# A change to a kernel

A Trainium2 kernel in raw Bass. Each change is traced through the code before it is run; then its result is given, and at the end why.

## The inputs

From the reference program:

~~~python
D_MODEL = 1024
BATCH = 1
SEQ = 512
DEPTH = 1
CHUNK = 64
N_MIXERS = 3
N_LAYERS_A = len(range(0, DEPTH, N_MIXERS))
N_LAYERS_B = len(range(1, DEPTH, N_MIXERS))
N_LAYERS_C = len(range(2, DEPTH, N_MIXERS))
RMS_EPS = 1e-6
D_FF = 4 * D_MODEL
CONV_W = 4
GDN_DK = 128
GDN_DV = 128
GDN_HEADS = D_MODEL // GDN_DK
GDN_QK = GDN_HEADS * GDN_DK
GDN_V = GDN_HEADS * GDN_DV
GDN_CONV_CH = 2 * GDN_QK + GDN_V
GDN_IN = GDN_CONV_CH + GDN_V + 2 * GDN_HEADS
S5_GROUP = 16
S5_GROUPS = D_MODEL // S5_GROUP
S5_STATE = 64
M2_INNER = 2 * D_MODEL
M2_HEAD_DIM = 64
M2_HEADS = M2_INNER // M2_HEAD_DIM
M2_GROUPS = 8
M2_HPG = M2_HEADS // M2_GROUPS
M2_STATE = 128
M2_BC = M2_GROUPS * M2_STATE
M2_CONV_CH = M2_INNER + 2 * M2_BC
M2_IN = M2_INNER + M2_CONV_CH + M2_HEADS
HEAD_DIM = 64
CONV_HEADS = 4
ATTN_HEADS = 8
SGU_HEADS = 4
CONV_W_2 = CONV_HEADS * HEAD_DIM
ATTN_W = ATTN_HEADS * HEAD_DIM
SGU_W = SGU_HEADS * HEAD_DIM
D_MIX = CONV_W_2 + ATTN_W + SGU_W
CONV_WIDTH = 3
def setup_inputs(seed=0):
    out = dict(first_inputs(seed))
    for name, value in second_inputs(seed + 1).items():
        if name != "x":
            out[name + "_2"] = value
    return out
def setup_inputs(seed=0):
    import zlib
    import numpy as np
    out = dict(_drawn_inputs(seed))
    spreads = {}
    factors = {'norm_mlp_g': 2.73,
     'gdn_o_norm_g': 3.709,
     'q_norm_g_2': 5.472,
     'k_norm_g_2': 7.43,
     'sgu_norm_g_2': 6.456,
     'sgu_b_2': 4.743,
     'norm3_g_2': 35.703}
    for name, (base, spread) in spreads.items():
        noise = np.random.default_rng([zlib.crc32(name.encode()), seed]).standard_normal(out[name].shape)
        drawn = base * np.exp(spread * noise) if base else spread * noise
        out[name] = __import__('jax').numpy.asarray(drawn.astype(out[name].dtype))
    for name, factor in factors.items():
        out[name] = (out[name] * factor).astype(out[name].dtype)
    return out
~~~

## The kernel

This version passes the check below. Parts that the changes do not touch are left out, as marked.

~~~python
from contextlib import ExitStack
import numpy as np
import concourse.bass as bass
from concourse import mybir
ACT = mybir.ActivationFunctionType
ALU = mybir.AluOpType
F32 = mybir.dt.float32
F32R = mybir.dt.float32r
P = 128
T = 512
D = 1024
KT = D // P
H = 8
C = T // P
# ... lines 15 to 17 left out
PAIRS = 4
TAPS = 4
HD = 64
TAPS2 = 3
LN_EXP = "natural_log_exp_and_others"
NEG = -1e30
# ... lines 24 to 36 left out
                      ("sgu_g", 2), ("a_log", 8), ("dt_b", 8)):
    PC[_name] = (_n, _n + _width)
    _n += _width
NPAR = _n
# ... lines 41 to 47 stand in the diff
            const, reg, per = const + reg * per, 0, 0
        assert per % 4 == 0
        self.const, self.reg, self.per = const, reg, per
    def plus(self, n):
# ... lines 52 to 58 left out
def build(nc, a, out):
    ctx = ExitStack()
    with ctx:
        def sb(name, shape, dt=F32):
            return ctx.enter_context(nc.sbuf_tensor(name, shape, dt))
        def bank(name):
            return ctx.enter_context(nc.psum_tensor(name, [P, T], F32))
        def sem(name):
            return ctx.enter_context(nc.semaphore(name))
        h = sb("h", [P, KT, T])
        xh, xl = sb("xh", [P, KT, T], F32R), sb("xl", [P, KT, T], F32R)
        yh, yl = sb("yh", [P, KT, T], F32R), sb("yl", [P, KT, T], F32R)
# ... lines 71 to 73 left out
        cst = sb("cst", [P, CST])
        keep = sb("kept", [P, 3 * P])
        par = sb("par", [P, NPAR + KT + 1])
        xpad = sb("xpad", [P, T + 4])
        work = sb("work", [P, 29 * T])
        ident, ones, tri = keep[:, 0:P], keep[:, P:2 * P], keep[:, 2 * P:3 * P]
        def W(n, m=1):
            return work[:, n * T:(n + m) * T]
        def ch(ap, c):
            return ap[:, c * P:(c + 1) * P]
# ... lines 84 to 108 left out
        Ti, TT, Xs, kb, kd, vb = W(16), W(17), W(18), W(19), W(20), W(21)
        nw, qd, vn, eg, osq, yb = W(22), W(23), W(24), W(25), W(26), W(27)
        S = W(28)[:, 0:P]
        tabs = W(28)[:, 128:288]
        tab5 = tabs.rearrange("p (x h) -> p x h", h=H)
        tcur = W(28)[:, 288:308]
        cwc = W(28)[:, 308:320]
        small = W(28)[:, 320:512]
# ... lines 117 to 119 left out
        ps = [bank(f"ps{n}") for n in range(6)]
        proj = nc.dram_tensor("proj", (P, KT, T), F32, kind="Internal").ap()
# ... lines 122 to 148 left out
        tt0_d, id_d = sem("tt_pairs"), sem("tt_identity")
        x_sq = sem("x_square_sums")
        s_keep = sem("kept_in")
        y_free = sem("yh_read")
# ... lines 153 to 161 stand in the diff
                                             sem("qk2_normed"))
        cv, y_hi, y_lo = sem("conv2_steps"), sem("y2_hi"), sem("y2_lo")
        gelu_d, sg_sq, sg_sum, sg_ln, sg_rs, sg_n, sg_tr, sg_w, sg_mm, sg_b, sg_y = (
            sem("gelu_done"), sem("sgu_squared"), sem("sgu_sums"), sem("sgu_ln"), sem("sgu_rstd"), sem("sgu_normed"),
            sem("sgu_transposed"), sem("sgu_masked"), sem("sgu_mm"), sem("sgu_biased"), sem("sgu_y"))
        p_in, p_hi, p_lo, ple_mm, ple_cp = sem("p_in"), sem("p_hi"), sem("p_lo"), sem("ple_tiles"), sem("ple_copied")
        pp_out, pp_in = [sem("proj_out0"), sem("proj_out1")], sem("proj_in")
        gate_s, gate_p, h_final = sem("gate_sigmoid"), sem("gated"), sem("h_final")
# ... lines 170 to 177 stand in the diff
        ph, pl = yh[:, 0:2, :], yl[:, 0:2, :]
        praw = W(12, 2).rearrange("p (k t) -> p k t", k=2)
        stage = [W(8, 4), W(12, 4)]
        pp = W(4, 8)
        pp3 = pp.rearrange("p (k t) -> p k t", t=T)
        gz = [W(14), W(15)]
        vtok, sgy = [W(12), W(13)], [W(14), W(15)]
        sg_cp = [sem("sgu_v_copied0"), sem("sgu_v_copied1")]
        def zps(n, kb, at, w):
# ... lines 187 to 197 stand in the diff
        def load_unit(sp, n, b):
            if not isinstance(n, int) or n >= 2:
                sp.wait_ge(lo_done, n - 1)
            sp.dma_start(raw[b][:].unsqueeze(1), a["weights"][:, bass.ds(n, 1), :]).then_inc(w_in[b], 16)
# ... lines 202 to 211 left out
        def split_hi(act, u):
# ... lines 213 to 215 left out
            nc.scalar.activation(slot(u)[0][:], raw[u.const % 2][:], ACT.Copy).then_inc(hi_done, 1)
        def split_lo(dve, u):
# ... lines 218 to 220 left out
            hi, lo = slot(u)
            nc.vector.tensor_tensor(lo[:], raw[u.const % 2][:], hi[:].bitcast(F32), ALU.subtract).then_inc(lo_done, 1)
# ... lines 223 to 226 left out
        def unit_steps(pe, u, mh, ml, gate=None, order=range(KT), freed=None):
            b, (whi, wlo), dst = u.const % 2, slot(u), accumulator(u)
            pe.wait_ge(lo_done, u.number(1))
            if not u.known_below(2) and dst is acc[b]:
                beside = u.per == 0 and u.const in (U_OUT1 + 6, U_OUT1 + 7)
                pe.wait_ge(evac[b], u.half(-2 if beside else 0))
            for n, k in enumerate(order):
                if gate is not None:
                    gate(k)
                hi, lo = ch(whi, k), ch(wlo, k)
# ... lines 237 to 248 left out
        def _(sp):
# ... lines 250 to 256 left out
            sp.dma_start(W(21)[:, 0:P], a["w_ab"]).then_inc(s_wab, 16)
            load_unit(sp, 1, 1)
            sp.dma_start(cst[:, 0:6 * HD], a["levels"]).then_inc(s_cst, 16)
            load_units(sp, 2, U_OUT1 + 4)
            sp.wait_ge(xs_d, H * 6)
            sp.dma_start(cst[:], a["cst2"]).then_inc(s_cst, 16)
# ... lines 263 to 275 left out
        def pe_gate_steps(pe):
            def mm():
                pe.wait_ge(g_dve, 1)
                for k in range(KT):
                    hi, lo = wh[3][:, k * 16:(k + 1) * 16], wl[3][:, k * 16:(k + 1) * 16]
# ... lines 281 to 293 left out
            def row():
                pe.wait_ge(g_dve, 8)
                nc.tensor.transpose(ps[4][0:64, 0:P], tabs[:, 0:64], ident).then_inc(g_pe, 1)
# ... lines 297 to 317 left out
        def pe_head_steps(pe, i, project):
            b = i - 1
            past = not isinstance(i, int) or i > 1
# ... lines 321 to 406 left out
            def os(c):
                def step():
# ... lines 409 to 412 left out
                    if c < C - 1:
                        nc.tensor.matmul(ps[4][:, 0:P], ch(kd, c), ch(vn, c), start=True, stop=True).then_inc(su_d, 1)
# ... lines 415 to 453 left out
        def pe_gdn(pe, i, head, project, out_steps=None):
# ... lines 455 to 490 left out
            if project:
                for _ in todo:
                    pass
        def pe_mlp(pe, base, g, x0, first, freed=None):
# ... lines 495 to 503 left out
            for n in range(KT):
# ... lines 505 to 509 left out
                run_unit(pe, u, yh, yl, gate, freed=freed if n == KT - 1 else None)
        def hid_count(base, g):
            return (0 if base == U_FF1 else FF_GROUPS * KT) + g * KT
        def rstd_mm(pe, sums):
            pe.wait_ge(accs_t, sums)
            nc.tensor.matmul(ps[0][:], ones, accb, start=True, stop=True).then_inc(rs_mm, 1)
        accb, rstd = W(27), W(28)
        yl_done = sem("hidden_split")
        hid_sq, hid_h = sem("hidden_squared"), sem("hidden_hi")
        def pe_pair_steps(pe, i):
            b = i - 1
            past = not isinstance(i, int) or i > 1
            def vtok():
# ... lines 523 to 525 left out
                for c in range(C):
                    last = nc.tensor.transpose(ch(ps[5], c), ch(vr, c), ident)
                last.then_inc(vt_mm, 1)
            def scores():
                pe.wait_ge(qk_n, i * 2)
# ... lines 531 to 561 stand in the diff
                pe.wait_ge(vt_d, i)
                if past:
                    pe.wait_ge(al_d, b)
                for kb, (_, _, at) in enumerate(ZAT):
                    for n in range(2):
# ... lines 567 to 573 stand in the diff
                pe.wait_ge(qk_ln, i * 2)
                pe.wait_ge(vt_d, i)
            nc.tensor.matmul(ps[n][:], blk, (qs, ks)[n], start=True, stop=True).then_inc(qk_sum, 1)
        def pe_proj(pe, n):
# ... lines 578 to 583 left out
            for m in range(4):
                for k in range(2):
                    hi, lo = ch(wh[u % 4], k * 4 + m), ch(wl[u % 4], k * 4 + m)
                    nc.tensor.matmul(ps[2 + m][:], hi, ph[:, k, :], start=(k == 0), stop=False)
# ... lines 588 to 595 stand in the diff
                pe.wait_ge(s_cst, 32)
                def gate(k):
                    pe.wait_ge(xl_done, 2 * KT + k + 1)
                pe_proj(pe, 0)
# ... lines 600 to 610 left out
                pe.wait_ge(tri_d, 2)
# ... lines 612 to 616 left out
            for at, step in enumerate(pe_pair_steps(pe, i)):
                step()
                for _ in range(ATT_FILL[at]):
                    next(todo)
                    done += 1
                    if normed and done in QK_AT:
                        pe_qk_sum(pe, i, QK_AT.index(done))
            for _ in todo:
                pass
        def pe_conv_sgu(pe):
            for t in range(2):
                pe.wait_ge(sg_sq, t + 1)
                nc.tensor.matmul(ps[5 - t][:], blk, (qs, ks)[t], start=True, stop=True).then_inc(sg_sum, 1)
            run_unit(pe, Unit(U_CONV + 4), xh, xl)
            for t in range(2):
                pe.wait_ge(sg_n, t + 1)
                for c in range(C):
                    last = nc.tensor.transpose(ch(ps[t], c), ch((qn, kn)[t], c), ident)
# ... lines 635 to 638 left out
            pe.wait_ge(al_d, PAIRS)
# ... lines 640 to 650 left out
        def mixed_gate(k):
            if k < 2:
                nc.tensor.wait_ge(y_lo, (1, 4)[k])
            elif k == 2:
                nc.tensor.wait_ge(al_d, PAIRS)
# ... lines 656 to 665 left out
        def _(pe):
# ... lines 667 to 699 left out
        def act_rstd(act, n, src, dst, scale):
            act.wait_ge(rs_mm, n)
            nc.scalar.activation(dst, src, ACT.Ln, scale=scale, bias=EPS).then_inc(lnd, 1)
            act.wait_ge(lnd, n)
            nc.scalar.activation(dst, dst, ACT.Exp, scale=-0.5).then_inc(rst, 1)
        def act_gate_steps(act):
            def s1():
                act.wait_ge(g_dve, 4)
                nc.scalar.activation(small[:, 64:96], small[:, 0:32], ACT.Abs).then_inc(g_act, 1)
                act.wait_ge(g_act, 2)
                nc.scalar.activation(small[:, 64:96], small[:, 64:96], ACT.Exp, scale=-1.0).then_inc(g_act, 1)
                act.wait_ge(g_act, 3)
                nc.scalar.activation(small[:, 64:96], small[:, 64:96], ACT.Ln, bias=1.0).then_inc(g_act, 1)
                nc.scalar.activation(small[:, 128:160], small[:, 32:64], ACT.Exp, scale=-1.0).then_inc(g_act, 1)
                nc.scalar.activation(small[:, 160:168], par[:, PC["a_log"][0]:PC["a_log"][1]], ACT.Exp).then_inc(g_act, 1)
            def s2():
                act.wait_ge(g_dve, 8)
                nc.scalar.activation(tabs[:, 64:96], tabs[:, 0:32], ACT.Exp).then_inc(g_act, 1)
                nc.scalar.activation(tabs[:, 96:160], tabs[:, 96:160], ACT.Exp).then_inc(g_act, 1)
            def s3():
                act.wait_ge(g_dve, 10)
                act.dma_start(rows.rearrange("s c h t -> (s c h) t"), W(23)[0:64, 0:P]).then_inc(g_dma, 16)
# ... lines 722 to 729 left out
        def act_decay(act, h):
# ... lines 731 to 738 left out
            nc.scalar.activation(dec, dec, ACT.Exp, scale=-1.0).then_inc(dec_d, 1)
        def act_knorm(act, h):
# ... lines 741 to 743 left out
            nc.scalar.activation(sqk, kap, ACT.Ln).then_inc(lnk_d, 1)
            act.wait_ge(lnk_d, h + 1)
            nc.scalar.activation(sqk, sqk, ACT.Exp, scale=0.5).then_inc(sk_d, 1)
        def act_onorm(act, i):
            act.wait_ge(oss_d, i)
            nc.scalar.activation(osq, ps[4][:], ACT.Ln, scale=1.0 / P, bias=EPS * EPS * P).then_inc(oln, 1)
            act.wait_ge(oln, i)
            nc.scalar.activation(osq, osq, ACT.Exp, scale=-0.5).then_inc(ors, 1)
        def act_gdn(act, i, head, project):
            b = i - 1
            past = not isinstance(i, int) or i > 1
            def xcopy():
                act.wait_ge(x_d, b * 6 + 6)
                act.wait_ge(tx_d, b * 6 + 5)
                nc.scalar.activation(Xs[HD:, 0:C * HD], ps[0][HD:, 0:C * HD], ACT.Copy).then_inc(xs_d, 1)
            def first_tap(n):
# ... lines 760 to 770 left out
                nc.scalar.activation(buf, xpad[:, 3:3 + T], ACT.Copy, scale=cwc[:, tap:tap + 1]).then_inc(tap3_d, 1)
            def vn_copy(c):
# ... lines 773 to 775 left out
                nc.scalar.activation(ch(vn, c), ch(ps[3], c), ACT.Copy, scale=rhoc[:, c:c + 1]).then_inc(vn_d, 1)
# ... lines 777 to 779 left out
            if not head:
# ... lines 781 to 797 left out
                nc.scalar.activation(eg, grow, ACT.Exp).then_inc(eg_d, 1)
# ... lines 799 to 821 left out
            nc.scalar.activation(sq, qc, ACT.Square, scale=EPS ** 0.5 * P).then_inc(qsq_d, 1)
# ... lines 823 to 850 left out
            if project:
                act.wait_ge(qd_d, i)
                nc.scalar.activation(eg, grow, ACT.Exp).then_inc(eg_d, 1)
# ... lines 854 to 876 left out
        def act_yh(act, i):
            act.wait_ge(yb_d, i)
            nc.scalar.activation(yh[:, bass.ds(i - 1, 1), :], yb.unsqueeze(1), ACT.Copy).then_inc(yh_d, 1)
        def act_nw(act, i):
# ... lines 881 to 883 left out
            nc.scalar.activation(nw[:, P:], ps[1][:, P:], ACT.Copy, scale=-1.0).then_inc(nw_d, 1)
# ... lines 885 to 890 left out
        def act_norm_tile(act, m, b, half, gname):
# ... lines 892 to 894 left out
            nc.scalar.activation(xh[:, m, :], h[:, m, :], ACT.Copy, scale=pc(gname, m)).then_inc(xh_done, 1)
            if n > KT:
                act.wait_ge(accs_t, n - KT)
            nc.scalar.activation(W(26), h[:, m, :], ACT.Square).then_inc(sqs, 1)
            if gname == "fn_g":
                if m > 0:
                    act.wait_ge(sums2, m)
                nc.scalar.activation(sq2, h[:, m, :], ACT.Square, scale=pc("fin_g", m)).then_inc(sqs2, 1)
        def act_mlp(act, base, g, first, last, gname):
            for n in range(KT):
# ... lines 905 to 914 left out
                nc.scalar.activation(yh[:, n, :], hs, ACT.Copy).then_inc(hid_h, 1)
            for n in range(KT):
# ... lines 917 to 919 left out
                if last and base == U_FF1 and n == KT - 1:
                    act.wait_ge(p_in, 16)
                    act.wait_ge(y_free, 1)
                    nc.scalar.activation(ph, praw, ACT.Copy).then_inc(p_hi, 1)
                if last:
                    act_norm_tile(act, n, u.const % 2, u.half(1), gname)
        hr, hs = W(24), W(25)
        def act_rsqrt(act, buf, src, scale, summed, summed_n, ln_sem, rs_sem, n):
            act.wait_ge(summed, summed_n)
            nc.scalar.activation(buf, src, ACT.Ln, scale=scale, bias=EPS).then_inc(ln_sem, 1)
            act.wait_ge(ln_sem, n)
            nc.scalar.activation(buf, buf, ACT.Exp, scale=-0.5).then_inc(rs_sem, 1)
        def act_proj(act, n):
# ... lines 933 to 936 left out
            for m in range(4):
# ... lines 938 to 941 left out
                nc.scalar.activation(ch5(stage[n], m), ps[2 + m][:], ACT.Copy).then_inc(ple_cp if m < 3 else evac[u % 2], 1)
            act.wait_ge(ple_cp, 3 * n + 3)
            act.wait_ge(evac[u % 2], u // 2 + 1)
            act.dma_start(proj[:, 4 * n:4 * n + 4, :], stage[n].rearrange("p (k t) -> p k t", t=T)).then_inc(pp_out[n], 16)
        def act_att(act, i, head, project):
            b = i - 1
            past = not isinstance(i, int) or i > 1
            normed = not (isinstance(i, int) and i == PAIRS)
            def hi(n):
# ... lines 951 to 977 stand in the diff
                act.wait_ge(evac[u.const % 2], u.half(1))
                if head:
                    act.wait_ge(qk_n, i * 2)
                nc.scalar.activation((qs, ks)[n], (qr, kr)[n], ACT.Square).then_inc(qk_sq, 1)
            def rsqrt(n):
                act_rsqrt(act, (qs, ks)[n], ps[n][:], 1.0 / HD, qk_sum, i * 2 + n + 1, qk_ln, qk_rs, i * 2 + n + 1)
            if not head:
# ... lines 985 to 987 left out
                hi(0)
                act_rsqrt(act, r1, r1, 1.0 / D, scale_d, 2, ln2, rs2, 2)
                hi(1)
                square(0)
                square(1)
                hi(2)
                rsqrt(0)
                rsqrt(1)
# ... lines 996 to 1003 stand in the diff
            if past:
# ... lines 1005 to 1018 stand in the diff
            if normed:
                rsqrt(1)
        def act_conv_sgu(act):
# ... lines 1022 to 1030 left out
            for t in range(2):
                act_rsqrt(act, (qs, ks)[t], ps[5 - t][:], 1.0 / HD, sg_sum, t + 1, sg_ln, sg_rs, t + 1)
            act.wait_ge(cv, 5)
            nc.scalar.activation(yh[:, 0, :], qr, ACT.Copy).then_inc(y_hi, 1)
            act.wait_ge(sg_tr, 1)
            nc.scalar.activation(vtok[0], ps[0][:], ACT.Copy).then_inc(sg_cp[0], 1)
            split_hi(act, Unit(U_CONV + 7))
            for t in range(2):
                act.wait_ge(sg_y, t + 1)
                nc.scalar.activation(yh[:, 6 + t, :], sgy[t], ACT.Copy).then_inc(y_hi, 1)
            act.wait_ge(cv, 10)
            nc.scalar.activation(yh[:, 1, :], kr, ACT.Copy).then_inc(y_hi, 1)
# ... lines 1043 to 1051 left out
        def _(act):
# ... lines 1053 to 1055 left out
            for k in range(KT):
                if k % 2 == 0:
                    act.wait_ge(s_x[k // 2], 16)
                nc.scalar.activation(xh[:, k, :], h[:, k, :], ACT.Copy, scale=pc("mix_g", k)).then_inc(xh_done, 1)
            act.wait_ge(s_wab, 16)
            nc.scalar.activation(wh[3][:, 0:P], W(21)[:, 0:P], ACT.Copy).then_inc(g_act, 1)
            split_hi(act, Unit(1))
            for k in range(KT):
                nc.scalar.activation(W(11 + k), h[:, k, :], ACT.Square).then_inc(sqs, 1)
# ... lines 1065 to 1095 left out
        def dve_gate_steps(dve):
            def s1():
                dve.wait_ge(g_pe, 1)
                nc.vector.tensor_tensor(W(22)[0:16, :], ps[1][0:16, :], xrstd[0:16, :], ALU.mult).then_inc(g_dve, 1)
            def s2a():
# ... lines 1101 to 1103 left out
                nc.vector.tensor_tensor(small[:, 0:32].rearrange("p (c h) -> p c h", c=C), src[:, 0], dtb,
                                        ALU.add).then_inc(g_dve, 1)
                nc.vector.tensor_copy(small[:, 32:64].rearrange("p (c h) -> p c h", c=C), src[:, 1]).then_inc(g_dve, 1)
            def s2b():
                dve.wait_ge(g_act, 6)
                nc.vector.scalar_tensor_tensor(out=small[:, 64:96], in0=small[:, 0:32], scalar=0.0, in1=small[:, 64:96],
                                               op0=ALU.max, op1=ALU.add).then_inc(g_sp, 1)
# ... lines 1111 to 1115 left out
                nc.vector.tensor_scalar(small[:, 128:160], small[:, 128:160], 1.0, None, ALU.add).then_inc(g_sp, 1)
                dve.wait_ge(g_sp, 2)
                nc.vector.reciprocal(tabs[:, 32:64], small[:, 128:160]).then_inc(g_dve, 1)
            def s2c():
# ... lines 1120 to 1124 left out
                nc.vector.tensor_tensor(tabs[:, 96:128], tabs[:, 128:160], tabs[:, 0:32], ALU.subtract).then_inc(g_dve, 1)
            def s3():
# ... lines 1127 to 1130 left out
                nc.vector.tensor_copy(W(23)[0:64, 0:P], ps[4][0:64, 0:P]).then_inc(g_dve, 1)
            return s1, s2a, s2b, s2c, s3
        g_sp = sem("gate_dve_inner")
        def dve_gdn(dve, i, head, project):
            b = i - 1
            past = not isinstance(i, int) or i > 1
            def take(n):
# ... lines 1138 to 1143 left out
                nc.vector.tensor_tensor(xpad[:, 3:3 + T], acc[u.const % 2][:], xrstd, ALU.mult).then_inc(evac[u.const % 2], 1)
# ... lines 1145 to 1150 left out
            def conv_steps(n):
# ... lines 1152 to 1156 left out
                for j in (2, 1, 0):
                    if j < 2:
                        dve.wait_ge(conv_st, i * 9 + 3 * n + 2 - j)
                    nc.vector.scalar_tensor_tensor(out=buf, in0=xpad[:, j:j + T], scalar=tap(j), in1=buf,
                                                   op0=ALU.mult, op1=ALU.add).then_inc(conv_st, 1)
# ... lines 1162 to 1165 left out
            def upd(n):
# ... lines 1167 to 1172 left out
                if n < 5:
                    nc.vector.tensor_tensor(chunk_halves(Ti, n, 0), packed(ps[1], n), chunk_halves(Ti, n, 0),
                                            ALU.add).then_inc(t_d, 1)
# ... lines 1176 to 1190 left out
            def next_tables():
                dve.wait_ge(conv_st, i * 9)
                nc.vector.tensor_copy(cwc.unsqueeze(2), cwall[:, :, bass.ds(i, 1)]).then_inc(cwc_d, 1)
                if head:
                    dve.wait_ge(ua_d, i)
                nc.vector.tensor_copy(tcg.unsqueeze(2), tab5[:, 0:C, bass.ds(i, 1)]).then_inc(tcg_d, 1)
# ... lines 1197 to 1202 left out
            def next_knorm():
                dve.wait_ge(ksq_d, i + 1)
                nc.vector.tensor_reduce(kap, c3(Xs), mybir.AxisListType.X, ALU.add).then_inc(kap_d, 1)
                dve.wait_ge(kap_d, i * 3 + 1)
                nc.vector.tensor_scalar(kap, kap, EPS, None, ALU.add).then_inc(kap_d, 1)
# ... lines 1208 to 1217 left out
            def next_pairs():
# ... lines 1219 to 1223 left out
                nc.vector.tensor_tensor(odd, odd, eye, ALU.add).then_inc(tt0_d, 1)
# ... lines 1225 to 1227 left out
            if not head:
# ... lines 1229 to 1241 left out
                nc.vector.tensor_copy(tcg.unsqueeze(2), tab5[:, 0:C, bass.ds(i, 1)]).then_inc(tcg_d, 1)
# ... lines 1243 to 1260 left out
            nc.vector.tensor_copy(tcur.unsqueeze(2), tab5[:, :, bass.ds(b, 1)]).then_inc(tcur_d, 1)
# ... lines 1262 to 1327 left out
            def state(c):
# ... lines 1329 to 1331 left out
                else:
                    dve.wait_ge(s_d, b * 3 + c)
                    nc.vector.scalar_tensor_tensor(out=S, in0=S, scalar=tc(4, c), in1=ps[4][:, 0:P],
                                                   op0=ALU.mult, op1=ALU.add).then_inc(s_d, 1)
# ... lines 1336 to 1347 left out
        def dve_osum(dve, i):
            dve.wait_ge(osq_d, i)
            dve.wait_ge(qsq_d, i)
            nc.vector.tensor_tensor(osq, osq, sq, ALU.add).then_inc(osum_d, 1)
# ... lines 1352 to 1359 left out
        def dve_yl(dve, i):
            b = i - 1
            dve.wait_ge(yh_d, i)
            nc.vector.tensor_tensor(yl[:, bass.ds(b, 1), :], yb.unsqueeze(1),
                                    yh[:, bass.ds(b, 1), :].bitcast(F32), ALU.subtract).then_inc(yl_d, 1)
# ... lines 1365 to 1369 left out
        def dve_stream_add(dve, m, u):
            b = u.const % 2
            dve.wait_ge(unit_done, u.number(1))
            nc.vector.tensor_tensor(h[:, m, :], accumulator(u)[:], h[:, m, :], ALU.add).then_inc(evac[b], 1)
        def dve_stream_norm(dve, m, gname):
# ... lines 1375 to 1377 left out
            nc.vector.scalar_tensor_tensor(out=xl[:, m, :], in0=h[:, m, :], scalar=pc(gname, m),
                                           in1=xh[:, m, :].bitcast(F32), op0=ALU.mult, op1=ALU.subtract).then_inc(xl_done, 1)
# ... lines 1380 to 1386 left out
            if gname == "fn_g":
# ... lines 1388 to 1390 left out
                else:
                    dve.wait_ge(sums2, m)
                    ins = nc.vector.tensor_tensor(sum2, sum2, sq2, ALU.add)
                ins.then_inc(sums2, 1)
        def dve_mlp(dve, base, g, first, last, gname):
            for n in range(KT):
# ... lines 1397 to 1408 left out
                nc.vector.tensor_tensor(yl[:, n, :], hs, yh[:, n, :].bitcast(F32), ALU.subtract).then_inc(yl_done, 1)
            for n in range(KT):
# ... lines 1411 to 1413 left out
                if last and base == U_FF1 and n == KT - 1:
                    dve.wait_ge(p_hi, 1)
                    nc.vector.tensor_tensor(pl, praw, ph.bitcast(F32), ALU.subtract).then_inc(p_lo, 1)
# ... lines 1417 to 1421 left out
        def dve_att(dve, i, head, project):
            b = i - 1
            past = not isinstance(i, int) or i > 1
# ... lines 1425 to 1441 stand in the diff
                    dve.wait_ge(z_d, i)
                nc.vector.scalar_tensor_tensor(out=(qn, kn)[n], in0=(qr, kr)[n], scalar=pc(("q_g8", "k_g")[n]),
                                               in1=(qs, ks)[n], op0=ALU.mult, op1=ALU.mult).then_inc(qk_n, 1)
            def gating():
# ... lines 1446 to 1449 left out
                else:
                    dst = uv.rearrange("p (j t) -> p j t", t=T)[:, bass.ds(i, 1), :]
                    nc.vector.tensor_tensor(dst, acc[u.const % 2][:].unsqueeze(1), tscale.unsqueeze(1), ALU.mult)\
                      .then_inc(evac[u.const % 2], 1)
            if not head:
# ... lines 1455 to 1473 left out
                dve.wait_ge(pp_out[0], 16)
                gating()
                for m in range(KT):
                    nc.vector.scalar_tensor_tensor(out=h[:, m, :], in0=h[:, m, :], scalar=pc("fin_g", m), in1=rf,
# ... lines 1478 to 1489 stand in the diff
            dve_take(dve, i, 2, vr if normed else conv_in[2])
            if not normed:
                dve_conv(dve, 0)
            lo(3)
            if normed:
                normal(1)
                gating()
# ... lines 1497 to 1508 stand in the diff
            last = U_CONV + 3 * t + 2
            for u in (last - 1, last):
                dve.wait_ge(evac[u % 2], u // 2 + 1)
            nc.vector.tensor_tensor(xpad[:, 3:3 + T], ci, hi_, ALU.mult).then_inc(cv, 1)
            dve.wait_ge(cv, 5 * t + 1)
            nc.vector.tensor_scalar(dst, xpad[:, 3:3 + T], pc("conv2_w", 3 * t + 2), None, ALU.mult).then_inc(cv, 1)
            for n, j in enumerate((1, 0)):
                dve.wait_ge(cv, 5 * t + 2 + n)
                nc.vector.scalar_tensor_tensor(out=dst, in0=xpad[:, 1 + j:1 + j + T], scalar=pc("conv2_w", 3 * t + j),
                                               in1=dst, op0=ALU.mult, op1=ALU.add).then_inc(cv, 1)
            dve.wait_ge(cv, 5 * t + 4)
            nc.vector.tensor_tensor(dst, dst, bi, ALU.mult).then_inc(cv, 1)
        def dve_conv_sgu(dve):
            def y_low(n, k, src):
                dve.wait_ge(y_hi, n + 1)
                nc.vector.tensor_tensor(yl[:, k, :], src, yh[:, k, :].bitcast(F32), ALU.subtract).then_inc(y_lo, 1)
            def gate(t):
                dve.wait_ge(sg_mm, t + 1)
                bias = bsT[:, t * P:(t + 1) * P].unsqueeze(1).broadcast_to([P, C, P])
                nc.vector.tensor_tensor(c3(sgy[t]), c3(ps[2 + t][:]), bias, ALU.add).then_inc(sg_b, 1)
# ... lines 1529 to 1531 left out
            nc.vector.tensor_tensor(c3(wsT), c3(wsT), over_chunks(tri), ALU.mult).then_inc(sg_w, 1)
            split_lo(dve, Unit(U_CONV + 6))
            for t in range(2):
                dve.wait_ge(sg_rs, t + 1)
                nc.vector.scalar_tensor_tensor(out=(qn, kn)[t], in0=ch5(uv, 2 + t), scalar=pc("sgu_g", t),
# ... lines 1537 to 1540 left out
            nc.vector.tensor_copy(vtok[1], ps[1][:]).then_inc(sg_cp[1], 1)
# ... lines 1542 to 1549 left out
        def dve_final(dve):
            def finish(n):
# ... lines 1552 to 1554 left out
                nc.vector.tensor_tensor(h[:, n, :], h[:, n, :], gz[n % 2], ALU.add).then_inc(h_final, 1)
# ... lines 1556 to 1565 left out
        def _(dve):
# ... lines 1567 to 1569 left out
            for k in range(KT):
                dve.wait_ge(xh_done, k + 1)
                nc.vector.scalar_tensor_tensor(out=xl[:, k, :], in0=h[:, k, :], scalar=pc("mix_g", k),
                                               in1=xh[:, k, :].bitcast(F32), op0=ALU.mult, op1=ALU.subtract).then_inc(xl_done, 1)
            dve.wait_ge(g_act, 1)
            nc.vector.tensor_tensor(wl[3][:, 0:P], W(21)[:, 0:P], wh[3][:, 0:P].bitcast(F32), ALU.subtract).then_inc(g_dve, 1)
            split_lo(dve, Unit(1))
            nc.vector.tensor_copy(cwc.unsqueeze(2), cwall[:, :, bass.ds(0, 1)]).then_inc(cwc_d, 1)
            dve.wait_ge(s_keep, 16)
            nc.vector.tensor_copy(c3(TT0), over_chunks(ident)).then_inc(id_d, 1)
            for k in range(1, KT):
# ... lines 1581 to 1583 left out
                nc.vector.tensor_tensor(accb, W(11) if k == 1 else accb, W(11 + k), ALU.add).then_inc(x_sq, 1)
# ... lines 1585 to 1626 left out
def constants():
    j, i = np.mgrid[0:P, 0:P]
    keep = np.concatenate([j == i, j >= 0, j <= i], axis=1).astype(np.float32)
    levels = []
    for n in range(LEVELS - 1):
        s = 1 << n
# ... lines 1633 to 1640 stand in the diff
        return w[row:row + D, col:col + P].reshape(KT, P, P).transpose(1, 0, 2).reshape(P, D)
    w_in, w_out, w1, w2, w_in2, w_out2, w12, w22, proj, gate = weights
    units = [unit(w_in, sec * D + i * P) for i in range(H) for sec in (1, 0, 2, 3)]
    units += [unit(w_out, m * P) for m in range(KT)]
# ... lines 1645 to 1647 left out
    units += [proj[:, n * T:(n + 1) * T].reshape(2, P, T).transpose(1, 0, 2).reshape(P, D) for n in range(2)]
    heads = 2 * HD * PAIRS
# ... lines 1650 to 1657 left out
    return np.stack(units, axis=1)
# ... lines 1659 to 1662 left out
def launch(x, bacc, run):
    def tiles(v):
        return np.asarray(v).reshape(-1, P).T
    x = {k: np.asarray(v) for k, v in x.items()}
    cw = x["gdn_conv_w"][0].reshape(TAPS, 3, H, P).transpose(3, 1, 0, 2).reshape(P, -1)
    cw2 = x["conv_w_2"][0].reshape(TAPS2, 2, P).transpose(2, 1, 0).reshape(P, -1)
    params = np.concatenate([
        tiles(x["norm_mix_g"][0]), tiles(x["norm_mlp_g"][0]), tiles(x["final_norm_g"]), tiles(x["norm1_g_2"][0]),
        tiles(x["norm2_g_2"][0]), tiles(x["norm3_g_2"][0]), cw, cw2, tiles(x["gdn_o_norm_g"][0]),
        tiles(np.tile(x["q_norm_g_2"][0], 2)), tiles(np.tile(x["k_norm_g_2"][0], 2)), tiles(x["sgu_norm_g_2"][0]),
        np.broadcast_to(x["gdn_a_log"][0], (P, H)), np.broadcast_to(x["gdn_dt_bias"][0], (P, H)),
    ], axis=1)
    keep, levels, second = constants()
    sgu_w = x["sgu_w_2"][0].transpose(2, 0, 1).reshape(P, -1)
    sgu_b = np.repeat(x["sgu_b_2"][0].reshape(2, 2, P), HD, axis=1).transpose(1, 0, 2).reshape(P, -1)
# ... lines 1678 to 1691 left out
~~~

## The check

Each version is built for the chip and then run in the instruction-level simulator with its race detector on. The run must end, and the outputs must be finite and agree with the reference within bounds. A version can fail by a data race, a semaphore race, a deadlock, NaN or inf, wrong values, a read of memory that it has not written, or a refusal by the build. The simulator fills memory that was never written with NaN and refuses most reads of bytes that still belong to an earlier tile.

## Change 1, to the kernel above

~~~diff
--- before.py
+++ after.py
@@ -41,7 +41,7 @@
 ZAT = ((0, 0, 0), (1, 0, T), (2, 0, 2 * T), (1, 3 * P, T + 3 * P))
 ZBANK = ((0, T), (T, T), (2 * T, 2 * P))
 ZW = 2 * T + 2 * P
-CST = 1280
+CST = 1024
 class Unit:
     def __init__(self, const, reg=0, per=0):
         if isinstance(reg, int):
@@ -153,9 +153,10 @@
         sqs2, sums2, rs2_mm, ln2, rs2 = (sem("squares2"), sem("sq_sums2"), sem("rstd2_mm"), sem("ln2_done"),
                                          sem("rstd2_ready"))
         scale_d, h_scaled = sem("token_scale"), sem("stream_scaled")
-        vt_mm, vt_d, z_d, abs_d, ez_d, lz_d, sp_d = (sem("v2_transposed"), sem("v2_copied"), sem("scores_ready"),
+        vt_mm, vt_d, z_d, abs_d, ez_d, lz_d, rl_d = (sem("v2_transposed"), sem("v2_copied"), sem("scores_ready"),
                                                     sem("abs_scores"), sem("exp_scores"), sem("ln_scores"),
-                                                    sem("softplus_done"))
+                                                    sem("relu_scores"))
+        sc_d, ew_d, tr_d = sem("suffix_scanned"), sem("weights_by_query"), sem("weights_transposed")
         lw_d, aw_d, av_d, ah_d, al_d = (sem("log_weights"), sem("weights_ready"), sem("attended"),
                                         sem("attended_hi"), sem("attended_lo"))
         qk_sq, qk_sum, qk_ln, qk_rs, qk_n = (sem("qk2_squared"), sem("qk2_sums"), sem("qk2_ln"), sem("qk2_rstd"),
@@ -170,8 +171,9 @@
         qr, kr, qs, ks = W(0), W(1), W(2), W(3)
         qn, kn, vr, vt = W(4), W(5), W(6), W(7)
         uv = W(8, 4)
-        az, spz = W(12, 3)[:, 0:ZW], W(15, 3)[:, 0:ZW]
-        aw = [W(18, 3)[:, 0:ZW], W(26, 3)[:, 0:ZW]]
+        az = [W(12, 3)[:, 0:ZW], W(15, 3)[:, 0:ZW]]
+        rz = [W(18, 3)[:, 0:ZW], W(26, 3)[:, 0:ZW]]
+        aw = az
         tscale = W(22)
         conv_in = [W(n) for n in (23, 24, 25, 6, 26, 27)]
         sq2, sum2, rf, r1 = W(20), W(19), W(18), W(17)
@@ -187,11 +189,12 @@
             return ps[3 * n + ZAT[kb][0]][:, at:at + w]
         def zbank(n, z):
             return ps[3 * n + z][:, 0:ZBANK[z][1]]
-        sph, spl = [yh[:, k, :] for k in (0, 1, 6)], [yl[:, k, :] for k in (0, 1, 6)]
-        ntri_r, nones_r, negm_r, ident_r = (ch(yh[:, 7, :], n) for n in range(4))
-        sh_d, sl_d, tri_d = sem("softplus_hi"), sem("softplus_lo"), sem("triangle_copied")
-        blk = ch(cst, 3)
-        wsT, bsT = cst[:, 4 * P:8 * P], cst[:, 8 * P:10 * P]
+        negm_r, ident_r = (ch(yh[:, 7, :], n) for n in range(2))
+        tri_d = sem("mask_copied")
+        blk = ch(cst, 1)
+        wsT, bsT = cst[:, 2 * P:6 * P], cst[:, 6 * P:8 * P]
+        def q_region(j):
+            return ZAT[j][2], T - j * P
         block = ctx.enter_context(nc.Block())
         def exists(u):
             return u.per != 0 or u.const < U_END
@@ -531,31 +534,28 @@
                 if past:
                     pe.wait_ge(aw_d, b * 2)
                     pe.wait_ge(al_d, b)
-                for kb in (0, 1, 3, 2):
-                    if kb == 2:
+                for j in (0, 1, 3, 2):
+                    qb = C - 1 - j
+                    if j == 2:
                         pe.wait_ge(vt_d, i)
                     for n in range(2):
                         rows_ = slice(HD * n, HD * (n + 1))
-                        nc.tensor.matmul(zps(n, kb, ZAT[kb][1], T - kb * P), ch(kn, kb)[rows_, :], qn[rows_, kb * P:],
-                                         start=(kb < 3), stop=False, skip_group_check=True)
+                        nc.tensor.matmul(zps(n, j, ZAT[j][1], T - j * P), ch(qn, qb)[rows_, :], kn[rows_, 0:T - j * P],
+                                         start=(j < 3), stop=False, skip_group_check=True)
                 for n in range(2):
-                    for kb in range(C):
-                        last = nc.tensor.matmul(zps(n, kb, ZAT[kb][1], P), ident_r, negm_r, start=False, stop=False,
-                                                skip_group_check=True)
+                    for j in range(C):
+                        last = nc.tensor.matmul(zps(n, j, ZAT[j][1] + (C - 1 - j) * P, P), ident_r, negm_r, start=False,
+                                                stop=True, skip_group_check=True)
                 last.then_inc(z_d, 1)
-            def suffix(n):
+            def turn(n):
                 def step():
-                    for part, ready in ((sph, sh_d), (spl, sl_d)):
-                        pe.wait_ge(ready, (b * 2 + n + 1) * 3)
-                        for kb, (z, at, _) in enumerate(ZAT):
-                            for k2 in range(kb, C):
-                                z2, at2, _ = ZAT[k2]
-                                last = nc.tensor.matmul(zps(n, kb, at + (k2 - kb) * P, T - k2 * P),
-                                                        ntri_r if k2 == kb else nones_r,
-                                                        part[z2][:, at2:at2 + T - k2 * P],
-                                                        start=False, stop=(part is spl and k2 == C - 1),
-                                                        skip_group_check=True)
-                    last.then_inc(lw_d, 1)
+                    pe.wait_ge(ew_d, (b * 2 + n + 1) * 3)
+                    for kb in (0, 1, 3, 2):
+                        for qb in range(kb, C):
+                            at = ZAT[C - 1 - qb][2] + kb * P
+                            last = nc.tensor.transpose(zps(n, kb, ZAT[kb][1] + (qb - kb) * P, P), rz[n][:, at:at + P], ident)
+                        if kb != 1:
+                            last.then_inc(tr_d, 1)
                 return step
             def attend():
                 pe.wait_ge(aw_d, i * 2)
@@ -567,7 +567,7 @@
                         last = nc.tensor.matmul(ps[3][HD * n:HD * (n + 1), kb * P:], ch(vt, kb)[:, HD * n:HD * (n + 1)],
                                                 aw[n][:, at:at + T - kb * P], start=(kb == 0), stop=(kb == C - 1))
                 last.then_inc(av_d, 1)
-            return [vtok, scores, suffix(0), suffix(1), attend]
+            return [vtok, scores, turn(0), turn(1), attend]
         def pe_qk_sum(pe, i, n):
             pe.wait_ge(qk_sq, i * 2 + n + 1)
             if not isinstance(i, int) or i > 0:
@@ -588,8 +588,8 @@
                     nc.tensor.matmul(ps[2 + m][:], hi, pl[:, k, :], start=False, stop=False)
                     mm = nc.tensor.matmul(ps[2 + m][:], lo, ph[:, k, :], start=False, stop=(k == 1))
                 mm.then_inc(unit_done if m == 3 else ple_mm, 1)
-        ATT_FILL = [0, 10, 7, 3, 12]
-        QK_AT = (21, 25)
+        ATT_FILL = [0, 14, 7, 4, 7]
+        QK_AT = (22, 26)
         def pe_att(pe, i, head, project):
             normed = not (isinstance(i, int) and i == PAIRS)
             if not head:
@@ -951,27 +951,24 @@
                 split_hi(act, Unit(U_ATT + n + 2, i, 4))
             def soft(n):
                 act.wait_ge(z_d, i)
-                if n > 0 or past:
-                    act.wait_ge(sp_d, (b * 2 + n) * 3)
-                for z, (at, w) in enumerate(ZBANK):
-                    last = nc.scalar.activation(az[:, at:at + w], zbank(n, z), ACT.Abs)
-                last.then_inc(abs_d, 1)
-                act.wait_ge(abs_d, b * 2 + n + 1)
-                nc.scalar.activation(az, az, ACT.Exp, scale=-1.0).then_inc(ez_d, 1)
-                act.wait_ge(ez_d, b * 2 + n + 1)
-                for at, w in ZBANK:
-                    nc.scalar.activation(az[:, at:at + w], az[:, at:at + w], ACT.Ln, bias=1.0).then_inc(lz_d, 1)
-                if n > 0 or past:
-                    act.wait_ge(lw_d, b * 2 + n)
-                for z, (at, w) in enumerate(ZBANK):
-                    act.wait_ge(sp_d, (b * 2 + n) * 3 + z + 1)
-                    nc.scalar.activation(sph[z][:, 0:w], spz[:, at:at + w], ACT.Copy).then_inc(sh_d, 1)
-            def weights(n):
-                act.wait_ge(lw_d, b * 2 + n + 1)
                 if past:
                     act.wait_ge(av_d, b)
                 for z, (at, w) in enumerate(ZBANK):
-                    last = nc.scalar.activation(aw[n][:, at:at + w], zbank(n, z), ACT.Exp)
+                    last = nc.scalar.activation(az[n][:, at:at + w], zbank(n, z), ACT.Abs)
+                last.then_inc(abs_d, 1)
+                act.wait_ge(abs_d, b * 2 + n + 1)
+                nc.scalar.activation(az[n], az[n], ACT.Exp, scale=-1.0).then_inc(ez_d, 1)
+                act.wait_ge(ez_d, b * 2 + n + 1)
+                for at, w in ZBANK:
+                    nc.scalar.activation(az[n][:, at:at + w], az[n][:, at:at + w], ACT.Ln, bias=1.0).then_inc(lz_d, 1)
+            def weights(n):
+                for z, (at, w) in enumerate(ZBANK):
+                    act.wait_ge(lw_d, (b * 2 + n) * 3 + z + 1)
+                    nc.scalar.activation(rz[n][:, at:at + w], rz[n][:, at:at + w], ACT.Exp).then_inc(ew_d, 1)
+            def turned(n):
+                for z, (at, w) in enumerate(ZBANK):
+                    act.wait_ge(tr_d, (b * 2 + n) * 3 + z + 1)
+                    last = nc.scalar.activation(aw[n][:, at:at + w], zbank(n, z), ACT.Copy)
                 last.then_inc(aw_d, 1)
             def square(n):
                 u = Unit(U_ATT + n, i, 4)
@@ -996,8 +993,8 @@
                 hi(3)
                 act.wait_ge(pp_out[1], 16)
                 act.wait_ge(s_cst, 32)
-                nc.scalar.activation(yh[:, 7, 0:3 * P], cst[:, 0:3 * P], ACT.Copy).then_inc(tri_d, 1)
-                nc.scalar.activation(yh[:, 7, 3 * P:], ident, ACT.Copy).then_inc(tri_d, 1)
+                nc.scalar.activation(negm_r, ch(cst, 0), ACT.Copy).then_inc(tri_d, 1)
+                nc.scalar.activation(ident_r, ident, ACT.Copy).then_inc(tri_d, 1)
                 return
             hi(0)
             act.wait_ge(vt_mm, i)
@@ -1005,14 +1002,17 @@
                 act.wait_ge(av_d, b)
             nc.scalar.activation(vt, ps[5][:], ACT.Copy).then_inc(vt_d, 1)
             soft(0)
-            hi(1)
             soft(1)
             weights(0)
+            hi(1)
             if normed:
                 square(0)
+            turned(0)
+            weights(1)
+            if normed:
                 square(1)
             hi(2)
-            weights(1)
+            turned(1)
             if normed:
                 rsqrt(0)
             hi(3)
@@ -1425,17 +1425,36 @@
             normed = not (isinstance(i, int) and i == PAIRS)
             def lo(n):
                 split_lo(dve, Unit(U_ATT + n + 2, i, 4))
-            def softplus(n):
-                if n > 0 or past:
-                    dve.wait_ge(sl_d, (b * 2 + n) * 3)
+            def relu(n):
+                dve.wait_ge(z_d, i)
+                if past:
+                    dve.wait_ge(tr_d, b * 6)
+                else:
+                    dve.wait_ge(h_scaled, KT)
                 for z, (at, w) in enumerate(ZBANK):
-                    dve.wait_ge(lz_d, (b * 2 + n) * 3 + z + 1)
-                    nc.vector.scalar_tensor_tensor(out=spz[:, at:at + w], in0=zbank(n, z), scalar=0.0,
-                                                   in1=az[:, at:at + w], op0=ALU.max, op1=ALU.add).then_inc(sp_d, 1)
-                for z, (at, w) in enumerate(ZBANK):
-                    dve.wait_ge(sh_d, (b * 2 + n) * 3 + z + 1)
-                    nc.vector.tensor_tensor(spl[z][:, 0:w], spz[:, at:at + w], sph[z][:, 0:w].bitcast(F32),
-                                            ALU.subtract).then_inc(sl_d, 1)
+                    nc.vector.tensor_scalar(rz[n][:, at:at + w], zbank(n, z), 0.0, None, ALU.max).then_inc(rl_d, 1)
+            def suffix(n):
+                def scan(j):
+                    at, w = q_region(j)
+                    sums = rz[n][:, at:at + w][:, ::-1]
+                    nc.vector.tensor_tensor_scan(out=sums, data0=az[n][:, at:at + w][:, ::-1], data1=sums, initial=0.0,
+                                                 op0=ALU.add, op1=ALU.add).then_inc(sc_d, 1)
+                def weight(z, scanned):
+                    at, w = ZBANK[z]
+                    dve.wait_ge(sc_d, (b * 2 + n) * 4 + scanned)
+                    nc.vector.tensor_tensor(rz[n][:, at:at + w], zbank(n, z), rz[n][:, at:at + w],
+                                            ALU.subtract).then_inc(lw_d, 1)
+                dve.wait_ge(rl_d, (b * 2 + n) * 3 + 3)
+                dve.wait_ge(lz_d, (b * 2 + n) * 3 + 1)
+                scan(0)
+                dve.wait_ge(lz_d, (b * 2 + n) * 3 + 2)
+                scan(1)
+                scan(3)
+                weight(0, 1)
+                dve.wait_ge(lz_d, (b * 2 + n) * 3 + 3)
+                scan(2)
+                weight(1, 3)
+                weight(2, 4)
             def normal(n):
                 dve.wait_ge(qk_rs, i * 2 + n + 1)
                 if head:
@@ -1478,12 +1497,20 @@
                                                    op0=ALU.mult, op1=ALU.mult).then_inc(h_scaled, 1)
                 return
             lo(0)
-            softplus(0)
+            relu(0)
+            relu(1)
+            suffix(0)
             dve_take(dve, i, 0, qr if normed else conv_in[0])
+            suffix(1)
             lo(1)
             dve_take(dve, i, 1, kr if normed else conv_in[1])
-            softplus(1)
             lo(2)
+            dve.wait_ge(av_d, i)
+            nc.vector.tensor_scalar(yh[:, bass.ds(b + 2, 1), :], ps[3][:].unsqueeze(1), 1.0, None, ALU.mult)\
+              .then_inc(ah_d, 1)
+            dve.wait_ge(ah_d, i)
+            nc.vector.tensor_tensor(yl[:, bass.ds(b + 2, 1), :], ps[3][:].unsqueeze(1),
+                                    yh[:, bass.ds(b + 2, 1), :].bitcast(F32), ALU.subtract).then_inc(al_d, 1)
             if normed:
                 normal(0)
                 dve.wait_ge(vt_mm, i)
@@ -1497,12 +1524,6 @@
             else:
                 dve.wait_ge(vt_mm, PAIRS)
                 dve_take(dve, i, 3, conv_in[3])
-            dve.wait_ge(av_d, i)
-            nc.vector.tensor_scalar(yh[:, bass.ds(b + 2, 1), :], ps[3][:].unsqueeze(1), 1.0, None, ALU.mult)\
-              .then_inc(ah_d, 1)
-            dve.wait_ge(ah_d, i)
-            nc.vector.tensor_tensor(yl[:, bass.ds(b + 2, 1), :], ps[3][:].unsqueeze(1),
-                                    yh[:, bass.ds(b + 2, 1), :].bitcast(F32), ALU.subtract).then_inc(al_d, 1)
         def dve_conv(dve, t):
             ci, hi_, bi = conv_in[3 * t:3 * t + 3]
             dst = (qr, kr)[t]
@@ -1633,8 +1654,7 @@
         m = (j // (2 * s) == i // (2 * s)) & (j // s % 2 == 0) & (i // s % 2 == 1)
         levels.append(m[:, 1::2] if n == 0 else m.T.reshape(P, -1, 2, s)[:, :, 0].reshape(P, HD))
     levels = np.where(np.concatenate(levels, axis=1), np.float32(-1), np.float32(0))
-    second = np.concatenate([np.where(j >= i, -1.0, 0.0), np.full((P, P), -1.0), np.where(i <= j, NEG, 0.0),
-                             np.where(j // HD == i // HD, 1.0, 0.0)], axis=1).astype(np.float32)
+    second = np.concatenate([np.where(i >= j, NEG, 0.0), np.where(j // HD == i // HD, 1.0, 0.0)], axis=1).astype(np.float32)
     return keep, levels, second
 def pack(weights):
     def unit(w, col, row=0):
~~~

### Trace

1. Hunks in order.
- `CST` 1280→1024.
- `sp_d` is replaced by `rl_d`; `sc_d, ew_d, tr_d` are added.
- `az` becomes W(12..14) and W(15..17). `rz` is W(18..20) and W(26..28). `aw = az`.
- `sph/spl/ntri_r/nones_r` are removed; `negm_r, ident_r` move within yh[:,7]. `blk, wsT, bsT` move in `cst`. `q_region` is added.
- PE: scores become query-by-key, and `suffix` becomes the transposing `turn`. `ATT_FILL` and `QK_AT` change.
- ACT: `soft`, `weights`, the new `turned`, the constant copies and the order change.
- DVE: `relu` and scan `suffix` replace `softplus`; the `ah_d/al_d` block moves earlier.
- Host: `second` shrinks.

2. Constants. `second` is 128+128 columns; `sgu_w` gives 4P and `sgu_b` gives 2P, so 256+512+256 = 1024 = `CST`. `blk` is ch 1, `wsT` 2P:6P, `bsT` 6P:8P. The levels need `6 * HD` = 384 columns, which fit. The lines joining the host arrays are left out. `tri_d` still receives two increments, matching `pe.wait_ge(tri_d, 2)`.

3. Scores. Region j holds query block 3-j against keys 0:T-jP.
- j=0: bank 0, 512 columns. j=1: bank 1, 0:384. j=3: bank 1, 384:512. j=2: bank 2, 256.
- Does j=3 with start False accumulate on stale data? The start of j=1 clears the whole bank's bits, and j=1 sets only columns 0:384, so j=3 overwrites. The Trainium skill's PSUM page states that rule.
- The mask lands at `ZAT[j][1] + (C-1-j)*P`: 384 for j=0, 256 for j=1, 128 for j=2, 384 for j=3. Each is the diagonal key block. With row as query and column as key, `i >= j` masks key ≥ query, the same relation as the old `i <= j` on transposed axes.

4. Scan mathematics. `scan` runs backwards over keys: state = az + state + rz, where rz = max(z,0) and az = ln(1+exp(-|z|)). That is the inclusive suffix sum of softplus, as the old triangle `j >= i` plus ones blocks gave. A masked z of -1e30 adds 0 and leaves a weight of exp(-1e30) = 0, with no infinity. Output and data1 share the same reversed pattern, so each element is read before its own replacement. `weight` has one PSUM input, which is legal.

5. Scan counts, pair 1, n=0. `rl_d` reaches 3; scan(0) needs `lz_d` 1, scans 1 and 3 need 2, scan(2) needs 3. `sc_d` 1 frees bank 0's weight; 3 (after scans 0, 1, 3) frees bank 1; 4 frees bank 2. For pair 2, n=1 (b=1) the bases are 9 and 12, equal to three and four per half over three earlier halves. `q_region(3)` is 896:1024, inside bank 1's SBUF range 512:1024.

6. Turn. `ew_d` must reach (b*2+n+1)*3. For kb, qb the source is region 3-qb at key block kb; the destination is region kb at (qb-kb)*P, the layout `attend` reads. Increments come after kb 0, 3 and 2, three per half. Bank 1 is counted after both kb 1 and kb 3, so `turned` z=1 reads a complete bank. Later transposes go to other banks, so ACT reading bank 0 does not meet PE writing banks 1 or 2.

7. Can `turned` overwrite `az` while a scan still reads it? The chain is scans, `sc_d`, all three `lw_d`, all three `ew_d`, then `tr_d`; scan reads have ended. The next pair's `soft` waits `av_d` b, after attend has read `aw`. The next `relu` waits `tr_d` b*6, covering both halves' reads of `rz`.

8. First use of the new buffers. `rz[0]` covers `rf` at W(18); DVE waits `h_scaled` KT before writing. `az[1]` includes W(15), a `stage[1]` tile; ACT's head waits `pp_out[1]` 16. It also includes `r1` at W(17), formerly overwritten by DVE and now by ACT. The lines where DVE reads `r1` are left out, so that ordering is only partly visible.

9. PSUM reuse by `pe_qk_sum(0)` into ps[0]. `square(0)` now precedes `turned(0)`, so does `qk_sq` release the write too soon? Fills before turn(1) total 0+14+7 = 21, and `QK_AT[0]` is 22, after turn(1). turn(1) waited for weights(1), issued on ACT behind turned(0), and that engine is strict FIFO. The ps[1] write at 26 follows attend (25), which waited `aw_d` i*2.

10. Deadlock. Let U be the first unit of the four.
- Before turn(0), 14 steps run: all of U and six of U+1. turn(0) needs suffix(0) and weights(0), neither of which needs more PE work. square(0) needs take(0), which needs U at 8 steps.
- The next 7 reach five steps of U+2, needing lo(0) and take(0). turn(1) needs suffix(1), after take(0).
- The next 4 reach one step of U+3, needing lo(1) and take(1). hi(1) is before turned(0) on ACT; U+1 ended at step 16.
- square(1) waits take(1), and hi(2) precedes turned(1). DVE's `av_d` wait comes after lo(2), so attend can finish. normal(0) then needs rsqrt(0), whose sum was issued at 22. No cycle appears. The last pair omits squares and sums.

11. Moved `al` block. Attend writes ps[3] after `aw_d` i*2, so turned(1) has read it. The next scores wait `al_d` b. Rows b+2 are 2..5, away from row 7. The removed `sph/spl` waits protected buffers that no longer exist. `vtok` and `sgy` overwrite W(12..15) only after PE work or an `av_d` wait behind attend.

12. ACT and DVE on one bank. `soft` and `relu` both wait only `z_d`, then read banks 0..2, then 3..5. Nothing orders them. The bytes are only read, so no value can change by ordering; but the PSUM page says simultaneous ScalarE and VectorE reads of one bank and quadrant raise a collision on the chip. Old `softplus` stood behind `lz_d` and avoided this. Whether the simulated check reports two reads is not settled by the printed lines. It remains the main hazard.

13. Weighing. Layout, mask, scan, counts and PE order all agree by hand. The riskiest new write is ps[0] by the qk sum, closed by turn(1)'s `pe.wait_ge(ew_d, (b * 2 + n + 1) * 3)`. The unordered pair found is read against read, and one `r1` ordering is hidden. The forecast is a pass, with a bank conflict as the chief alternative.

Verdict before the run: it passes the check (chance of passing: 64 in 100).

### Result

The version failed with a data race.

~~~text
PsumBankConflict: PSUM bank conflict (core 0): DVE READ(ps0) and the earlier Activation READ(ps0) both use PSUM bank 2, partitions 0-31, and nothing orders them: the earlier instruction is Activation instruction #583 and engine DVE is only synchronized with Activation instructions through #582.
Prior Instruction I-6014 : ACT Activation wait:S[scores_ready]>=1 out=[dt.float32@work_set+6144:[[14848, 128], [1, 512]]] in=[dt.float32@ps0_set:[[512, 128], [1, 512]], 0, 1, 0] func=ActivationFunctionType.Abs 
Current Instruction I-7958 : DVE TensorScalarPtr wait:S[stream_scaled]>=8 out=[dt.float32@work_set+9216:[[14848, 128], [1, 512]]] in=[dt.float32@ps0_set:[[512, 128], [1, 512]], 0] op0=AluOpType.max reverse0=False op1=AluOpType.bypass reverse1=False apply_transpose=False is_tensor_scalar_addr=False is_scalar_tensor_tensor=False is_tensor_tensor_scan=False negate_second_output=False  update:S[relu_scores]++1
~~~

## Trying a fix

Step 12 found this fault: Activation #583 is the first `ACT.Abs` of `soft(0)` on `ps0`, and the DVE `ALU.max` is that of `relu(0)`; both have only `z_d` behind them. `relu(n)` must start after the `abs_d` increment of half `n`, which closes the three reads.

~~~diff
--- before.py
+++ after.py
@@ -1428,4 +1428,5 @@
             def relu(n):
                 dve.wait_ge(z_d, i)
+                dve.wait_ge(abs_d, b * 2 + n + 1)
                 if past:
                     dve.wait_ge(tr_d, b * 6)
~~~

One `abs_d` increment per half, on the last bank's Abs, makes `b * 2 + n + 1` the same count that ACT uses. Neither Abs group needs work that DVE places behind `relu`, so no cycle arises. While `relu(0)` reads banks of half 0, `soft(1)` reads the other three. The remaining risk is a fault hidden by this one, such as ACT overwriting `r1` at W(17), whose DVE readers are left out. A pass is more likely than not. Chance of passing: 77 in 100.

The patched version passed the check.

The run confirms that a wait on `abs_d` removes the bank conflict; the patched version was not run on a chip. The patch cures the fault. It gives up an overlap, since `relu(n)` now waits for all three Abs of its half before its first bank. The cause's "both have only `z_d` behind them" is false: `relu` also waits `h_scaled` or `tr_d`, and `soft` waits `av_d` in later pairs. None of these orders the two reads.

## Why change 1 failed

The deciding rule is that two engines may not use one PSUM bank in the same 32-partition quadrant unordered, even if both only read. It comes from the message, and the Trainium skill's PSUM page agrees. Before the change the max stood in `softplus`, behind `lz_d`, which ACT raised only after its own wait on `abs_d`. On a chip, the page reports, such reads raise `PSUM_COLLISION` when they overlap and mostly return wrong data, near the edge of the overlap even without the error.

The trace in hindsight. Step 12 reached the actual pair: "`soft` and `relu` both wait only `z_d`". Its "only" leaves out `h_scaled` and `tr_d`, neither of which covers the current Abs. It then went wrong in leaving open "Whether the simulated check reports two reads". The check fails a version by a data race, and the PSUM page cited in that step counts read against read among the collisions. Together they made a failure the likelier outcome. The clause "no value can change by ordering" does not hold for the chip, where colliding readers mostly get wrong data.

Step 13 repeated the error by setting the pair aside as "read against read" and ranking it below a pass. The missing order that step 12 found did not depend on timing, so it should have ranked first. The diff takes the max from behind `lz_d` and gives `relu` no replacement, which was the decisive evidence.

The recounts in steps 5, 6 and 10 hold against the printed code.

To carry over. When a change moves a PSUM read to an earlier point, check that a completion semaphore orders it against every other engine's access to that bank and quadrant. Count a ScalarE read beside a VectorE read as a conflict.
